# A change to a kernel

A Trainium2 kernel in raw Bass. Each change is traced through the code before it is run; then its result is given, and at the end why.

## The inputs

From the reference program:

~~~python
D_MODEL = 1024
BATCH = 1
SEQ = 4096
DEPTH = 1
DEC_BATCH = 8
DEC_SEQ = 16
PAST_LEN = 1024
CHUNK = 64
CONV_W = 4
LRU_WIDTH = 512
LRU_BLOCKS = 8
LRU_BLOCK = LRU_WIDTH // LRU_BLOCKS
LRU_C = 8.0
GDN_HEADS = 4
GDN_DK = 128
GDN_DV = 128
GDN_QK = GDN_HEADS * GDN_DK
GDN_V = GDN_HEADS * GDN_DV
GDN_CONV_CH = 2 * GDN_QK + GDN_V
MIX_WIDTH = LRU_WIDTH + GDN_V
IN_COLS = 2 * LRU_WIDTH + GDN_CONV_CH + GDN_V + 2 * GDN_HEADS
N_GROUPS = 4
EXPERTS_PER_GROUP = 8
N_EXPERTS = N_GROUPS * EXPERTS_PER_GROUP
TOP_K = 2
D_EXPERT = 256
ROW_BLOCK = 128
EPS = 1e-6
kernel_name = 'hybrid_rglru_gdn_hmoe_stream_step'
~~~

The reference program's inputs, by name, type and shape:

~~~text
x_prompt: float32 [1, 4096, 1024]
x_sample: float32 [8, 16, 1024]
state_lru_conv: float32 [1, 8, 3, 512]
state_lru_h: float32 [1, 8, 512]
state_gdn_conv: float32 [1, 8, 3, 1536]
state_gdn_S: float32 [1, 8, 4, 128, 128]
ln1_g: float32 [1, 1024]
ln2_g: float32 [1, 1024]
w_in: float32 [1, 1024, 3080]
lru_conv_w: float32 [1, 4, 512]
lru_conv_b: float32 [1, 512]
lru_wa: float32 [1, 8, 64, 64]
lru_ba: float32 [1, 512]
lru_wx: float32 [1, 8, 64, 64]
lru_bx: float32 [1, 512]
lru_lambda: float32 [1, 512]
gdn_conv_w: float32 [1, 4, 1536]
gdn_a_log: float32 [1, 4]
gdn_dt_bias: float32 [1, 4]
gdn_norm_g: float32 [1, 128]
w_out: float32 [1, 1024, 1024]
router_group_w: float32 [1, 1024, 4]
router_group_b: float32 [1, 4]
router_expert_w: float32 [1, 1024, 32]
router_expert_b: float32 [1, 32]
moe_w1: float32 [1, 32, 1024, 256]
moe_w3: float32 [1, 32, 1024, 256]
moe_w2: float32 [1, 32, 256, 1024]
final_g: float32 [1024]
~~~

## The kernel

This version passes the check below. Parts that the changes do not touch are left out, as marked.

~~~python
import concourse.bass as bass
from concourse import mybir
from contextlib import ExitStack
FP32 = mybir.dt.float32
I32 = mybir.dt.int32
U32 = mybir.dt.uint32
FP16 = mybir.dt.float16
ALU = mybir.AluOpType
ACT = mybir.ActivationFunctionType
AX = mybir.AxisListType
P = 128
D = 1024
KD = D // P
SEQ = 4096
SB, SL = 8, 16
GT = 4
GN = GT * P
HEADS = 4
LC = 4
QC = 12
CC = LC + QC
ZC = 4
FC = QC + ZC + LC
IN = 3080
NE, NGR, EPG = 32, 4, 8
FE = 256
EPS = 1e-6
# ... lines 28 to 34 stand in the diff
for _name, _w in (("ln1", KD), ("ln2", KD), ("cw", CC * 4), ("cb", LC), ("ba", LC), ("bx", LC), ("lam", LC),
                  ("alog", HEADS), ("dtb", HEADS), ("ng", 1), ("rb", NGR + NE), ("iota", NE),
                  ("stream", SB)):
    COLS[_name] = (_n, _n + _w)
    _n += _w
NCOL = _n
MATS = ["ident", "upto", "after", "upto_s", "after_s", "before", "ones"] + [f"level{s}" for s in LEVELS]
NMAT = len(MATS)
# ... lines 43 to 47 left out
class Steps:
    def __init__(self, sem, names, lead=1):
        self.sem, self.names, self.next, self.lead = sem, names, 0, lead
    def did(self, name):
        assert self.names[self.next] == name, (name, self.names[self.next])
        self.next = (self.next + 1) % len(self.names)
        return self.sem, 1
    def at(self, name, turn, back=0):
        n = len(self.names)
        return self.sem, turn * n + ((self.lead - back) * n + self.names.index(name) + 1)
    def begin(self, engine):
        engine.sem_inc(self.sem, self.lead * len(self.names))
def sequence():
    out = [("Y", 0), ("X", 0), ("Y", 1), ("X", 1), ("G", 0), ("Y", 2), ("X", 2), ("R", 0), ("G", 1), ("Y", 3), ("X", 3),
# ... lines 62 to 69 stand in the diff
    number = {s: n for n, s in enumerate(chunks)}
    NPB = 3
    column = {"X": 0, "Y": LC * P, "Q": 2 * LC * P, "Z": 2 * LC * P + QC * P}
    groups = SEQ // GN
    with ExitStack() as ctx:
        def sb(name, shape, dt=FP32):
            return ctx.enter_context(nc.sbuf_tensor(name, shape, dt))
        def sem(name):
# ... lines 78 to 84 stand in the diff
        ln16 = sb("ln16", [P, KD])
        junk = sb("junk", [P, D])
        win = sb("win", [P, 4, GN + 3])
        cv = sb("cv", [P, 4, GN])
        qo = sb("qo", [P, 4, GN])
        gy = sb("gy", [P, LC, GN])
# ... lines 91 to 96 left out
        gates = sb("gates", [P, 2, LC, P])
        ss = sb("ss", [P, GT])
        rs = sb("rs", [P, GT])
        neghalf = sb("neghalf", [P, GT])
        eps = sb("eps", [P, GT])
        carry = sb("carry", [P, CC, 3])
        carry_s = sb("carry_s", [P, CC, SB, 3])
        hl = sb("hl", [P, LC])
        hl_s = sb("hl_s", [P, LC, SB])
        sp8 = sb("sp8", [P, LC])
        nsp8 = sb("nsp8", [P, LC])
        nea = sb("nea", [P, HEADS])
        asum = sb("asum", [P, GT, HEADS])
        aabs = sb("aabs", [P, GT, HEADS])
        aexp = sb("aexp", [P, GT, HEADS])
        alog1 = sb("alog1", [P, GT, HEADS])
        amax = sb("amax", [P, GT, HEADS])
# ... lines 114 to 134 stand in the diff
        setup_in = sem("setup_in")
        gates_in = sem("gates_in")
        zeroed = sem("zeroed")
        gates_zero = sem("gates_zero")
        params = sem("params")
        x_in = [sem(f"x_in{t}") for t in range(GT)]
# ... lines 141 to 145 left out
        block = ctx.enter_context(nc.Block())
        @block.sync
        def _(sp):
            sp.dma_start(const[:, :, :], T["mats"]).then_inc(setup_in, 16)
            sp.dma_start(cols[:, :], T["cols"]).then_inc(setup_in, 16)
            sp.dma_start(carry_s[:, :, :, :], T["conv_s"]).then_inc(setup_in, 16)
            sp.dma_start(hl_s[:, :, :], T["h_s"]).then_inc(setup_in, 16)
            def load(g, n):
                for t in range(n):
                    sp.wait_ge(*pe_did.at(f"T{KD - 1}", g, back=1))
                    sp.dma_start(xt[:, t, :], T["x"][bass.ts(g * GT + t, P), :]).then_inc(x_in[t], 16)
            load(0, GT)
            for n, (c, w) in enumerate(wblocks):
# ... lines 159 to 167 left out
                if n >= 2:
                    sp.wait_ge(w_split, n - 1)
                sp.dma_start(stage[:, n % 2, :, 0:w], T["w_in"][:, :, c:c + w]).then_inc(weights_in[n % 2], 16)
# ... lines 171 to 175 left out
            done = 0
# ... lines 177 to 183 left out
            for dst, src in (("out_conv_p", carry[:, :, :]), ("out_h_p", hl[:, :]),
                             ("out_conv_s", carry_s[:, :, :, :]), ("out_h_s", hl_s[:, :, :])):
                sp.dma_start(T[dst], src).then_inc(states_out, 16)
            sp.wait_ge(states_out, 64)
        @block.gpsimd
        def _(pool):
# ... lines 190 to 194 left out
            def group(g, n):
                pool.wait_ge(*ss_did.at("ss", g))
                nc.gpsimd.tensor_tensor(ss[:, 0:n], ss[:, 0:n], eps[:, 0:n], ALU.add)
                pool.drain()
                pool.wait_ge(*xs_did.at("xs", g, back=1))
                nc.gpsimd.tensor_tensor(rs[:, 0:n], ss[:, 0:n], neghalf[:, 0:n], ALU.pow).then_inc(*rs_did.did("rs"))
# ... lines 201 to 203 left out
        @block.tensor
        def _(pe):
            pe_did.begin(pe)
            PARTS = ((w_hi, h_hi), (w_hi, h_lo), (w_lo, h_hi))
            pe.wait_ge(setup_in, 16 * 4)
            def group(g, nt, first=False):
# ... lines 210 to 221 stand in the diff
                    if kind in "YXQZ":
                        n = number[kind, m]
# ... lines 224 to 230 stand in the diff
                                ins = nc.tensor.matmul(pP[n % NPB][:, 0:N], w[:, k, c0:c0 + P], h[:, k, 0:N],
                                                       start=(k + i == 0), stop=(k == KD - 1 and i == 2))
                        ins.then_inc(*pe_did.did(f"{kind}{m}"))
                    elif kind == "G":
                        if first and m == 0:
                            pe.wait_ge(gates_in, 16 * 4 * LC)
                        pe.wait_ge(*dve_did.at(f"X{m}", g))
                        pe.wait_ge(*act_did.at(f"G{(m - 1) % LC}", g, back=int(m == 0)))
                        for b in range(2):
                            ins = nc.tensor.matmul(pG[b][:, 0:N], gates[:, b, m, :], cv[:, m, 0:N], start=True, stop=True)
# ... lines 241 to 247 stand in the diff
                            for k in range(KD):
                                for i, (w, h) in enumerate(PARTS):
                                    ins = nc.tensor.matmul(pB[:, t, :], h[:, k, t * P:(t + 1) * P],
                                                           w[:, k, IN - 2 * HEADS:IN],
                                                           start=(k + i == 0), stop=(k == KD - 1 and i == 2))
                        ins.then_inc(*pe_did.did("B0"))
            group(0, GT, first=True)
# ... lines 255 to 264 left out
        def _(act):
# ... lines 266 to 280 left out
            def norm(g, nt):
                for t in range(nt):
                    act.drain()
                    act.wait_ge(x_in[t], (g + 1) * 16)
                    if t == 0:
                        act.wait_ge(*rs_did.at("rs", g, back=1))
                    ins = nc.scalar.activation(junk[:, :], xt[:, t, :], ACT.Square, scale=D ** -0.5,
                                               accum_out=ss[:, t:t + 1])
                ins.then_inc(*ss_did.did("ss"))
            def split(n):
                c, w = wblocks[n]
                act.wait_ge(weights_in[n % 2], 16 * (n // 2 + 1))
                nc.scalar.activation(w_hi[:, :, c:c + w], stage[:, n % 2, :, 0:w], ACT.Copy, scale=W_SCALE
                                     ).then_inc(w_hi_ready, 1)
            def group(g, nt, stream, following, first=False):
# ... lines 296 to 308 stand in the diff
                        act.wait_ge(*pe_did.at(f"Y{m}", g))
                        act.wait_ge(*dve_did.at(f"R{m}", g, back=1))
                        nc.scalar.activation(gy[:, m, 0:N], pP[number[kind, m] % NPB][:, 0:N], ACT.Gelu_apprx_tanh,
                                             scale=PROJ).then_inc(*act_did.did(f"Y{m}"))
                    elif kind in "XQ":
                        c = m if kind == "X" else LC + m
                        o = (c - 4) % CC
                        act.wait_ge(*pe_did.at(f"{kind}{m}", g))
                        act.wait_ge(*dve_did.at(f"X{o}" if o < LC else f"Q{o - LC}", g, back=int(c < 4)))
                        nc.scalar.activation(window(c, 3, stream), shaped(pP[number[kind, m] % NPB][:, 0:N], stream),
                                             ACT.Copy, scale=PROJ).then_inc(*act_did.did(f"{kind}{m}"))
                    elif kind == "G":
                        act.drain()
                        act.wait_ge(*pe_did.at(f"G{m}", g))
                        act.wait_ge(*dve_did.at(f"R{(m - 2) % LC}", g, back=int(m < 2)))
                        nc.scalar.activation(rg[:, 0:N], pG[0][:, 0:N], ACT.Sigmoid, bias=col("ba", m))
# ... lines 325 to 327 left out
                        nc.scalar.activation(th[:, m % 2, 0:N], rg[:, 0:N], ACT.Tanh, scale=sp8[:, m:m + 1]
                                             ).then_inc(*act_did.did(f"G{m}"))
                    elif kind == "R":
                        act.wait_ge(*dve_did.at(f"G{m}", g))
                        nc.scalar.activation(th[:, m % 2, 0:N], th[:, m % 2, 0:N], ACT.Sqrt
                                             ).then_inc(*act_did.did(f"R{m}"))
                    elif kind == "O":
                        act.wait_ge(*dve_did.at(f"R{m}", g))
                        store(QC + ZC + m, oa[:, m % 2, 0:N], oa_out[m % 2])
                    elif kind == "S":
                        slot = m % 4
                        act.wait_ge(*dve_did.at(f"Q{m}", g))
                        act.wait_ge(qo_out[slot], g * 64 + (m // 4 + 1) * 16)
                        nc.scalar.activation(qo[:, slot, 0:N], cv[:, slot, 0:N], ACT.Silu).then_inc(*act_did.did(f"S{m}"))
                        act.drain()
                        store(m, qo[:, slot, 0:N], qo_out[slot])
                    elif kind == "Z":
                        act.wait_ge(*pe_did.at(f"Z{m}", g))
                        act.wait_ge(qo_out[m], g * 64 + 64)
                        nc.scalar.activation(qo[:, m, 0:N], pP[number[kind, m] % NPB][:, 0:N], ACT.Silu,
                                             scale=PROJ).then_inc(*act_did.did(f"Z{m}"))
                        act.drain()
                        store(QC + m, qo[:, m, 0:N], qo_out[m])
                    elif kind == "B":
                        act.wait_ge(*pe_did.at("B0", g))
                        act.wait_ge(*dve_did.at("Ba", g))
# ... lines 354 to 358 left out
                        nc.scalar.activation(alog1[:, 0:nt], aexp[:, 0:nt], ACT.Ln, bias=1.0).then_inc(*act_did.did("B0"))
            for s in qo_out:
                act.sem_inc(s, 16)
# ... lines 362 to 374 left out
        def _(dve):
            dve_did.begin(dve)
            xs_did.begin(dve)
            for s in oa_out:
                dve.sem_inc(s, 16)
# ... lines 380 to 383 left out
            def norm(g, nt):
                dve.wait_ge(*rs_did.at("rs", g))
                for t in range(nt):
                    ins = nc.vector.tensor_scalar(xt[:, t, :], xt[:, t, :], rs[:, t:t + 1], None, ALU.mult)
                ins.then_inc(*xs_did.did("xs"))
            def split(n):
                c, w = wblocks[n]
                dve.wait_ge(w_hi_ready, n + 1)
                nc.vector.scalar_tensor_tensor(w_lo[:, :, c:c + w], stage[:, n % 2, :, 0:w], W_SCALE,
                                               w_hi[:, :, c:c + w], ALU.mult, ALU.subtract).then_inc(w_split, 1)
            def group(g, nt, stream, following, first=False):
# ... lines 395 to 406 stand in the diff
                        c = m if kind == "X" else LC + m
                        slot = c % 4
                        cw = lambda j: col("cw", 4 * c + j)
                        old = shaped(win[:, slot, 0:SB * (SL + 3)], True)[:, :, 0:3] if stream else win[:, slot, 0:3]
                        new = shaped(win[:, slot, 0:SB * (SL + 3)], True)[:, :, SL:SL + 3] if stream else win[:, slot, N:N + 3]
                        dst = shaped(cv[:, slot, 0:N], stream)
                        dve.wait_ge(*act_did.at(f"{kind}{m}", g))
                        if c >= 8:
                            dve.wait_ge(*act_did.at(f"S{c - 8}", g))
                        elif c < 4:
                            dve.wait_ge(*act_did.at(f"S{QC - 4 + c}", g, back=1))
                        else:
                            dve.wait_ge(*pe_did.at(f"G{m}", g))
# ... lines 420 to 429 left out
                        ins.then_inc(*dve_did.did(f"{kind}{m}"))
                    elif kind == "G":
                        s = m % 2
                        dve.wait_ge(*act_did.at(f"G{m}", g))
# ... lines 434 to 436 left out
                        nc.vector.scalar_tensor_tensor(th[:, s, 0:N], asq[:, 0:N], 1.0, th[:, s, 0:N], ALU.add, ALU.mult
                                                       ).then_inc(*dve_did.did(f"G{m}"))
                    elif kind == "R":
                        s = m % 2
                        dve.wait_ge(*act_did.at(f"R{m}", g))
# ... lines 442 to 457 left out
                        dve.wait_ge(*act_did.at(f"Y{m}", g))
                        nc.vector.tensor_tensor(oa[:, s, 0:N], oa[:, s, 0:N], gy[:, m, 0:N], ALU.mult
                                                ).then_inc(*dve_did.did(f"R{m}"))
                    elif kind == "B":
# ... lines 462 to 464 left out
                        nc.vector.scalar_tensor_tensor(asum[:, 0:nt], pB[:, 0:nt, HEADS:], PROJ, dtb, ALU.mult, ALU.add
                                                       ).then_inc(*dve_did.did("Ba"))
                        dve.drain()
                        dve.wait_ge(*act_did.at("B0", g))
                        nc.vector.scalar_tensor_tensor(amax[:, 0:nt], asum[:, 0:nt], 0.0, alog1[:, 0:nt], ALU.max, ALU.add)
                        dve.drain()
                        nc.vector.tensor_tensor(gb[:, bass.ds(g * GT, nt), HEADS:], amax[:, 0:nt], neg, ALU.mult
                                                ).then_inc(*dve_did.did("B"))
# ... lines 473 to 481 left out
            nc.vector.tensor_copy(rs[:, 0:1], hl[:, 0:1]).then_inc(carries_ready, 1)
            dve.wait_ge(*ss_did.at("ss", groups))
            nc.vector.memset(junk[:, :], 0.0).then_inc(zeroed, 1)
MIX = """
# ... lines 486 to 510 left out
MIX = [tuple(s.split(".")) for s in MIX]
ENGINES = ("pe", "act", "dve", "pool")
def mix_phase(nc, T, gb, const, cols, eid, rank, wts, base):
    NT = tiles()
    H = HEADS
    with ExitStack() as ctx:
        def sb(name, shape, dt=FP32):
            return ctx.enter_context(nc.sbuf_tensor(name, shape, dt))
        def sem(name):
            return ctx.enter_context(nc.semaphore(name))
# ... lines 521 to 532 left out
        G = sb("G", [P, H, P])
# ... lines 534 to 545 left out
        S = sb("S", [P, H, P])
# ... lines 547 to 559 left out
        neghalf = sb("neghalf2", [P, 2 * H])
        eps = sb("eps2", [P, 2 * H])
# ... lines 562 to 592 left out
        XA, XB, XC, YA, YB, YC, YD, YE = [
            ctx.enter_context(nc.psum_tensor(f"bank{n}", [P, H, P], FP32)) for n in range(8)]
        flat = lambda b: b[:, :, :].rearrange("p h n -> p (h n)")
        done = {(st, e): Steps(sem(f"mix_{st}_{e}"), [n for a, n, b in MIX if a == st and b == e], lead=2)
# ... lines 597 to 614 left out
        def at(name, t, back=0):
            return owner[name].at(name, t, back)
# ... lines 617 to 645 left out
        def _(sp):
            def load(t, p):
                sp.wait_ge(*at("outA1", t, 2))
                sp.wait_ge(*at("mx", t, 2))
                sp.dma_start(ft[p][:, :, :], T["mixin"][:, :, bass.ts(t, P)]).then_inc(ft_in[p], 16)
                sp.wait_ge(*at("x2", t, 2))
                sp.dma_start(xr[p][:, :], T["x"][bass.ts(t, P), :]).then_inc(xr_in[p], 16)
# ... lines 653 to 663 left out
            sp.dma_start(T["out_S_p"], S[:, :, :]).then_inc(S_out, 16)
# ... lines 665 to 670 left out
        def _(pe):
            ident = mat("ident")
            def x_step(n, t, p, stream, did):
# ... lines 674 to 720 left out
                elif n[0] == "W":
# ... lines 722 to 726 left out
                    pe.wait_ge(*at(f"B{s}", t))
# ... lines 728 to 731 left out
                elif n[0] == "T":
# ... lines 733 to 736 left out
                    if s > 2:
                        pe.wait_ge(*at(f"Z{s // 2}c", t))
# ... lines 739 to 753 left out
            def y_step(n, t, p, stream, did):
                if n in ("KS", "QS"):
                    if n == "KS":
                        pe.wait_ge(*at("off", t, 2))
                        pe.wait_ge(*at("S", t, 1))
# ... lines 759 to 810 left out
                elif n == "oT":
                    pe.wait_ge(*at("S", t))
# ... lines 813 to 837 left out
                    nc.tensor.matmul(flat(YA)[:, 0:NE], mat("before"), OO[:, :], start=True, stop=True)
# ... lines 839 to 843 left out
        def _(act):
            def x_step(n, t, p, stream, did):
# ... lines 846 to 859 left out
                elif n == "ktc":
                    act.wait_ge(*at("dS", t, 2))
                    act.wait_ge(*at("kt", t))
                    nc.scalar.activation(ktok[p][:, :, :], XC[:, :, :], ACT.Copy).then_inc(*did(n))
# ... lines 864 to 870 left out
                elif n == "T1c":
                    act.wait_ge(*at("Z64", t, 1))
                    act.wait_ge(*at("T1", t))
                    nc.scalar.activation(Tm[:, :, :], XA[:, :, :], ACT.Copy).then_inc(*did(n))
                elif n[0] == "T":
                    act.drain()
                    act.wait_ge(*at(n[:-1], t))
                    nc.scalar.activation(Tm[:, :, :], XC[:, :, :], ACT.Copy).then_inc(*did(n))
                elif n == "Z64c":
                    act.wait_ge(*at("N", t, 2))
                    act.wait_ge(*at("Z64", t))
                    nc.scalar.activation(Zf[p][:, :, :], XA[:, :, :], ACT.Copy).then_inc(*did(n))
                elif n[0] == "Z":
                    act.drain()
                    act.wait_ge(*at(n[:-1], t))
                    nc.scalar.activation(Zm[:, :, :], XA[:, :, :], ACT.Copy).then_inc(*did(n))
            def y_step(n, t, p, stream, did):
# ... lines 888 to 893 left out
                elif n == "vh":
                    act.wait_ge(*at("N", t))
# ... lines 896 to 909 left out
                elif n == "st":
# ... lines 911 to 913 left out
                    act.dma_start(T["x2"][bass.ts(t, P), :], x2b[:, :]).then_inc(x2_out, 16)
                    nc.scalar.activation(junk[:, :], x2b[:, :], ACT.Square, scale=D ** -0.5, accum_out=s2[:, :]
                                         ).then_inc(*did(n))
                elif n == "sh":
                    act.wait_ge(*at("h2", t))
                    act.dma_start(T["h2"][bass.ts(t, P), :], h2b[:, :]).then_inc(h2_out, 16)
                    act.sem_inc(*did(n))
# ... lines 921 to 926 left out
        def _(pool):
# ... lines 928 to 930 left out
            def x_step(n, t, p, stream, did):
                if n == "rr":
                    pool.wait_ge(*at("sc", t, 1))
                    pool.wait_ge(*at("sse", t))
                    nc.gpsimd.tensor_tensor(rr[:, :], sse[:, :], neghalf[:, :], ALU.pow).then_inc(*did(n))
# ... lines 936 to 939 left out
                elif n[0] == "B":
                    s = int(n[1:])
                    pool.wait_ge(*at(f"W{s}", t, 1))
                    pool.wait_ge(*at("G", t))
                    nc.gpsimd.tensor_tensor(Bs[s][:, :, :], G[:, :, :], heads(mat(f"level{s}")), ALU.mult
                                            ).then_inc(*did(n))
            def y_step(n, t, p, stream, did):
# ... lines 947 to 954 left out
                elif n == "r2":
# ... lines 956 to 959 left out
                    nc.gpsimd.tensor_tensor(rs2[:, :], rs2[:, :], neghalf[:, 0:1], ALU.pow).then_inc(*did(n))
# ... lines 961 to 964 left out
                elif n == "sct":
                    pool.wait_ge(*at("off", t))
                    for k in range(2):
                        if k:
                            pool.wait_ge(ids_out, 32 * t + 16)
                        pool.sem_inc(scatters, 1)
# ... lines 971 to 973 left out
                    pool.sem_inc(*did(n))
            pool.wait_ge(weights_in, 16 * 3)
            pool.sem_inc(h2_out, 16)
# ... lines 977 to 980 left out
        def _(dve):
            def x_step(n, t, p, stream, did):
# ... lines 983 to 995 left out
                elif n == "sse":
# ... lines 997 to 999 left out
                    nc.vector.tensor_scalar(sse[:, :], flat(XB)[:, 0:2 * H], EPS, None, ALU.add).then_inc(*did(n))
# ... lines 1001 to 1030 left out
                elif n == "Z1":
# ... lines 1032 to 1035 left out
                    nc.vector.tensor_tensor(Zm[:, :, :], Bs[1][:, :, :], heads(mat("ident")), ALU.add).then_inc(*did(n))
                elif n[0] == "I":
                    dve.wait_ge(*at(f"W{n[1:]}", t))
                    nc.vector.tensor_tensor(WI[:, :, :], XB[:, :, :], heads(mat("ident")), ALU.add).then_inc(*did(n))
# ... lines 1040 to 1046 left out
            def y_step(n, t, p, stream, did):
# ... lines 1048 to 1060 left out
                elif n == "vd":
                    dve.wait_ge(*at("N", t))
# ... lines 1063 to 1087 left out
                elif n == "o":
# ... lines 1089 to 1091 left out
                    nc.vector.tensor_tensor(ob[:, :, :], YB[:, :, :], o1[:, :, :], ALU.add).then_inc(*did(n))
# ... lines 1093 to 1100 left out
                elif n == "x2":
# ... lines 1102 to 1106 left out
                    nc.vector.tensor_tensor(x2b[:, 512:], flat(YE), xr[p][:, 512:], ALU.add).then_inc(*did(n))
# ... lines 1108 to 1146 left out
                elif n == "r3":
# ... lines 1148 to 1159 left out
                    nc.vector.tensor_tensor(OO[:, :], O0[:, :], O1[:, :], ALU.add).then_inc(*did(n))
                    nc.vector.tensor_copy(wts[:, bass.ds(t, 1), :].rearrange("p a b -> p (a b)"), w2t[:, :])
                    nc.vector.tensor_copy(eid[:, bass.ds(t, 1), :].rearrange("p a b -> p (a b)"), e2[:, :])
                elif n == "off":
# ... lines 1164 to 1178 left out
                    for k in range(2):
                        ins = nc.vector.scalar_tensor_tensor(offs[k][:, :], e2[:, k:k + 1], float(NT * P), r2t[:, k:k + 1],
                                                             ALU.mult, ALU.add)
                    ins.then_inc(*did(n))
            nc.vector.memset(S[:, :, :], 0.0)
            nc.vector.memset(gw[:, :], 0.0)
            nc.vector.memset(base[:, :, :], 0.0)
            nc.vector.memset(gpad[:, :], -1e30)
            dve.sem_inc(x2_out, 16)
            dve.drain()
            program("dve", dve, x_step, y_step)
            dve.drain()
            nc.vector.tensor_copy(rjunk[:, 0:1], S[:, 0, 0:1]).then_inc(S_ready, 2)
EXPERTS = """
M.up.pe M.silu.act M.mul.dve
O.gT.pe O.gTc.act
T.T0.pe T.T1.pe T.T0c.act T.T1c.dve
# ... lines 1196 to 1202 stand in the diff
            return ctx.enter_context(nc.sbuf_tensor(name, shape, dt))
        cnt = sb("cnt", [P, NE], I32)
        nb = sb("nb", [P, NE])
        ones = sb("ones_r", [P, NE])
        end = sb("end", [P, NE])
        start = sb("start", [P, NE])
        hot = sb("hot", [P, 2 * NT, NE])
        first = sb("first", [P, 2 * NT])
        bi = sb("bi", [1, NB])
        past = sb("past", [1, NB, NE])
        be = sb("be", [1, NB])
        bs = sb("bs", [1, NB])
        lst = sb("lst", [1, NB])
        valid = sb("valid", [1, NB])
        bi_in = ctx.enter_context(nc.semaphore("bi_in"))
        block = ctx.enter_context(nc.Block())
# ... lines 1219 to 1224 stand in the diff
            iota = cols[:, COLS["iota"][0]:COLS["iota"][1]]
            v.tensor_scalar(cnt[:, :], base[:, 0, :], float(P - 1), None, ALU.add)
            v.memset(ones[:, :], 1.0)
            dve.drain()
            v.tensor_scalar(cnt[:, :], cnt[:, :], 7, None, ALU.logical_shift_right)
            dve.drain()
            v.tensor_copy(nb[:, :], cnt[:, :])
            dve.drain()
            v.tensor_tensor_scan(end[:, :], ones[:, :], nb[:, :], 0.0, ALU.mult, ALU.add)
# ... lines 1234 to 1237 left out
            v.tensor_tensor(hot[:, :, :], eid[:, :, :].rearrange("p t k -> p (t k)").unsqueeze(2).to_broadcast([P, 2 * NT, NE]),
# ... lines 1239 to 1256 left out
            v.tensor_copy(tabs["expert"][:, :], be[:, :])
            v.tensor_copy(tabs["end"][:, :], end[0:1, :])
            dve.drain()
            v.tensor_tensor(bs[:, :], bi[:, :], bs[:, :], ALU.subtract)
            v.tensor_scalar(lst[:, :], be[:, :], float(NT * P), -float(NE * NT * P), ALU.mult, ALU.add)
            v.tensor_scalar(tabs["slot"][:, :], tabs["expert"][:, :], 1, None, ALU.bitwise_and)
            dve.drain()
            v.scalar_tensor_tensor(lst[:, :], bs[:, :], float(P), lst[:, :], ALU.mult, ALU.add)
            dve.drain()
# ... lines 1266 to 1280 stand in the diff
        sil = [sb(f"sil{p}", [P, FE]) for p in range(2)]
        gu = [sb(f"gu{p}", [P, FE]) for p in range(2)]
        guT = [sb(f"guT{p}", [P, FE // P, P]) for p in range(2)]
        yb = [sb(f"yb{p}", [P, D]) for p in range(2)]
        TA, TB, M0, M1, GB, OA, OB = [ctx.enter_context(nc.psum_tensor(f"ebank{n}", [P, 512], FP32)) for n in range(7)]
# ... lines 1286 to 1292 stand in the diff
        y_out = [sem(f"y_out{p}") for p in range(2)]
        gathers = sem("gathers")
        def at(name, t, back=0):
            return owner[name].at(name, t, back)
        def turn(b, p):
            return (b - p) * 8 + 16
        def program(engine, begin, step):
            for key, d in done.items():
                if key[1] == engine:
                    d.begin(begin)
            def run(bt, bm, bo):
                for st, n, e in EXPERTS:
                    b = {"T": bt, "M": bm, "O": bo}[st]
                    if e == engine and b is not None:
                        step(n, b[0], b[1], done[st, e].did)
            run((0, 0), None, None)
            run((1, 1), (0, 0), None)
            with begin.Fori(0, (NB - 2) // 2) as pair:
                b = pair * 2
                run((b + 2, 0), (b + 1, 1), (b, 0))
                run((b + 3, 1), (b + 2, 0), (b + 1, 1))
            run(None, (NB - 1, 1), (NB - 2, 0))
            run(None, None, (NB - 1, 1))
# ... lines 1316 to 1334 stand in the diff
                where = pool.value_load(tabs["list"][0:1, bass.ds(b, 1)], min_val=0, max_val=NE * NT * P)
                pool.wait_ge(*at("T1", b, 2))
                pool.dma_start(idx[p][:, :], T["table"][bass.ds(where, P), :]).then_inc(idx_in[p], 16)
                pool.wait_ge(idx_in[p], turn(b, p))
                pool.sem_inc(gathers, 1)
                pool.indirect_dma_start(xb[p][:, :], None, T["h2"], bass.IndirectOffsetOnAxis(ap=idx[p][:, 0:1], axis=0)
                                        ).then_inc(rows_in[p], 16)
            with pool.Fori(0, NB // 2) as pair:
                fetch(pair * 2, 0)
                fetch(pair * 2 + 1, 1)
        @block.tensor
        def _(pe):
            ident = const[:, MATS.index("ident"), :]
# ... lines 1348 to 1389 left out
        def _(act):
            def step(n, b, p, did):
                if n == "T0c":
                    act.wait_ge(*at("up", b, 2))
                    act.wait_ge(*at("T0", b))
                    nc.scalar.activation(xT[p][:, 0:4, :].rearrange("p k n -> p (k n)"), TA[:, :], ACT.Copy).then_inc(*did(n))
# ... lines 1396 to 1404 left out
                elif n == "d0c":
                    act.wait_ge(y_out[p], turn(b, p))
                    act.wait_ge(*at("d0", b))
                    nc.scalar.activation(yb[p][:, 0:512], OA[:, :], ACT.Copy).then_inc(*did(n))
                elif n == "st":
                    act.wait_ge(*at("d0c", b))
                    act.wait_ge(*at("d1c", b))
                    act.dma_start(T["y"][bass.ts(b, P), :], yb[p][:, :]).then_inc(y_out[p], 16)
                    act.sem_inc(*did(n))
            for p in range(2):
                act.sem_inc(y_out[p], 16)
# ... lines 1416 to 1435 left out
def combine_phase(nc, T, dest, wts):
    NT = tiles()
    with ExitStack() as ctx:
        def sb(name, shape, dt=FP32):
            return ctx.enter_context(nc.sbuf_tensor(name, shape, dt))
        def sem(name):
            return ctx.enter_context(nc.semaphore(name))
        NS = 2
        final_row = sb("final_row", [P, D])
        at_row = [[sb(f"at_row{s}_{k}", [P, 1], I32) for k in range(2)] for s in range(NS)]
        yr = [[sb(f"yr{s}_{k}", [P, D]) for k in range(2)] for s in range(NS)]
        xx = [sb(f"xx{s}", [P, D]) for s in range(NS)]
        yo = [sb(f"yo{s}", [P, D]) for s in range(NS)]
        zo = [sb(f"zo{s}", [P, D]) for s in range(NS)]
        junk = sb("junk3", [P, D])
        ss = [sb(f"ss3_{s}", [P, 1]) for s in range(NS)]
# ... lines 1452 to 1463 stand in the diff
        def did(n):
            return done[n].did(n)
        def turn(t, p):
            return (t - p) * 8 + 16
        def every(engine, step):
            with engine.Fori(0, NT // 2) as pair:
                step(pair * 2, 0)
                step(pair * 2 + 1, 1)
            step(NT - 1, 0)
        @block.sync
        def _(sp):
            sp.dma_start(final_row[:, :], T["final_row"].to_broadcast([P, D])).then_inc(row_in, 16)
            def step(t, p):
                sp.wait_ge(*at("sum", t, 2))
                sp.dma_start(xx[p][:, :], T["x2"][bass.ts(t, P), :]).then_inc(x_in[p], 16)
            every(sp, step)
        @block.gpsimd
# ... lines 1481 to 1487 stand in the diff
                pool.wait_ge(*at("rows", t))
                pool.sem_inc(gathers, 1)
                for k in range(2):
                    pool.indirect_dma_start(yr[p][k][:, :], None, T["y"],
# ... lines 1492 to 1501 stand in the diff
                scale(pair * 2, 0)
                gather(pair * 2 + 2, 0)
                scale(pair * 2 + 1, 1)
                gather(pair * 2 + 3, 1)
            scale(NT - 3, 0)
            gather(NT - 1, 0)
            scale(NT - 2, 1)
            scale(NT - 1, 0)
# ... lines 1510 to 1521 stand in the diff
            for p in range(NS):
                act.sem_inc(out_done[p], 16)
            step(0, 0)
            with act.Fori(0, NT // 2) as pair:
                step(pair * 2 + 1, 1)
                store(pair * 2, 0)
                step(pair * 2 + 2, 0)
                store(pair * 2 + 1, 1)
# ... lines 1530 to 1533 left out
        def _(dve):
            for n in ("rows", "sum", "out"):
                done[n].begin(dve)
            def rows(t, p):
                for k in range(2):
                    ins = nc.vector.tensor_copy(at_row[p][k][:, :], dest[:, bass.ds(t * 2 + k, 1)])
                ins.then_inc(*did("rows"))
            def weight(t, k):
                return wts[:, bass.ds(t, 1), k:k + 1].rearrange("p a b -> p (a b)")
            def total(t, p):
                dve.wait_ge(*at("ss", t, 2))
# ... lines 1545 to 1548 left out
                nc.vector.scalar_tensor_tensor(yo[p][:, :], yr[p][1][:, :], weight(t, 1), yo[p][:, :], ALU.mult, ALU.add
                                               ).then_inc(*did("sum"))
            def out(t, p):
                dve.drain()
                dve.wait_ge(out_done[p], turn(t, p))
                dve.wait_ge(*at("rs", t))
# ... lines 1555 to 1570 left out
            with dve.Fori(0, NT // 2 - 1) as pair:
                pair_of(pair * 2, True)
            pair_of(NT - 3, False)
            out(NT - 1, 0)
def build(nc, T):
    with ExitStack() as ctx:
        gb = ctx.enter_context(nc.sbuf_tensor("gb", [P, tiles(), 2 * HEADS], FP32))
        const = ctx.enter_context(nc.sbuf_tensor("const", [P, NMAT, P], FP32))
        cols = ctx.enter_context(nc.sbuf_tensor("cols_sb", [P, NCOL], FP32))
        project_phase(nc, T, gb, const, cols)
        eid = ctx.enter_context(nc.sbuf_tensor("eid", [P, tiles(), 2], FP32))
        rank = ctx.enter_context(nc.sbuf_tensor("rank", [P, tiles(), 2], FP32))
        wts = ctx.enter_context(nc.sbuf_tensor("wts", [P, tiles(), 2], FP32))
        base = ctx.enter_context(nc.sbuf_tensor("base", [P, 2, NE], FP32))
        dest = ctx.enter_context(nc.sbuf_tensor("dest", [P, 2 * tiles()], I32))
# ... lines 1586 to 1593 stand in the diff
    i, j = np.arange(P)[:, None], np.arange(P)[None, :]
    same = i // SL == j // SL
    m = [i == j, i <= j, i > j, (i <= j) & same, (i > j) & same, i < j, i + j >= 0]
    m = [a.astype(np.float32) for a in m]
    for s in LEVELS:
        m.append(-((i // (2 * s) == j // (2 * s)) & (i // s < j // s)).astype(np.float32))
    return np.ascontiguousarray(np.stack(m, 1))
def kernel(**inputs):
# ... lines 1602 to 1605 left out
    NT = tiles()
    def chunks(v):
# ... lines 1608 to 1612 left out
    cols = {"ln1": chunks(a["ln1_g"][0]), "ln2": chunks(a["ln2_g"][0]), "cw": chunks(conv_w).reshape(P, -1),
# ... lines 1614 to 1620 left out
    w13 = np.concatenate([a["moe_w1"][0], a["moe_w3"][0]], 2).reshape(NE, KD, P, 2 * FE).transpose(0, 2, 1, 3)
    w2 = a["moe_w2"][0].reshape(NE, FE // P, P, D).transpose(0, 2, 1, 3)
# ... lines 1623 to 1644 left out
    T, feeds = {}, {}
# ... lines 1646 to 1648 left out
        T[name] = nc.dram_tensor("in_" + name, list(v.shape), mybir.dt.from_np(v.dtype), kind="ExternalInput").ap()
    for name, shape in outs.items():
        T[name] = nc.dram_tensor(name, list(shape), FP32, kind="ExternalOutput").ap()
    for name, (shape, dt) in scratch.items():
        T[name] = nc.dram_tensor(name, list(shape), dt).ap()
# ... lines 1654 to 1668 left out
~~~

## The check

Each version is built for the chip and then run in the instruction-level simulator with its race detector on. The run must end, and the outputs must be finite and agree with the reference within bounds. A version can fail by a data race, a semaphore race, a deadlock, NaN or inf, wrong values, a read of memory that it has not written, or a refusal by the build. The simulator fills memory that was never written with NaN and refuses most reads of bytes that still belong to an earlier tile. The race detector takes semaphore waits and drains, with what follows from them, as order. Queue order serves between TensorE's matmuls and transposes, except in the row-tile case below; on another engine it does not order a compute instruction's write after an earlier compute instruction's read, whatever the distance. It also counts as data races, when nothing orders them, two engines on one PSUM bank and 32-partition quadrant, reads included; two matmuls from different row tiles of one tiling mode into one bank and quadrant; and two Pool instructions in which different Q7 cores both read or both write the same 16 partitions, the cores being counted from each operand's start partition. A wait on an engine's compute instruction covers its earlier compute instructions. Most reads of SBUF or PSUM bytes last written under another tensor's name are refused, padding included.

## Change 1, to the kernel above

~~~diff
--- before.py
+++ after.py
@@ -28,7 +28,6 @@
 LEVELS = [1, 2, 4, 8, 16, 32, 64]
 W_SCALE, H_SCALE = 512.0, 16.0
 PROJ = 1.0 / (W_SCALE * H_SCALE)
-WB = P
 W13, W2 = KD * 2 * FE, (FE // P) * D
 COLS = {}
 _n = 0
@@ -62,8 +61,8 @@
            ("O", 0), ("R", 1), ("G", 2), ("Q", 0), ("O", 1), ("R", 2), ("G", 3), ("Q", 1), ("S", 0), ("O", 2), ("R", 3),
            ("Q", 2), ("S", 1), ("O", 3)]
     for m in range(3, QC):
-        out += [("Q", m), ("S", m - 1)] + [("N", 0)] * (m == 6)
-    return out + [("Z", 0), ("S", QC - 1), ("Z", 1), ("Z", 2), ("Z", 3), ("B", 0)]
+        out += [("Q", m), ("S", m - 1)] + [("N", 0)] * (m == 6) + [("B", 0)] * (m == 9)
+    return out + [("Z", 0), ("S", QC - 1), ("Z", 1), ("Z", 2), ("Z", 3)]
 def project_phase(nc, T, gb, const, cols):
     seq = sequence()
     chunks = [s for s in seq if s[0] in "YXQZ"]
@@ -78,7 +77,7 @@
             return ctx.enter_context(nc.semaphore(name))
         w_hi = sb("w_hi", [P, KD, IN], FP16)
         w_lo = sb("w_lo", [P, KD, IN], FP16)
-        stage = sb("stage", [P, 2, KD, WB])
+        stage = sb("stage", [P, 2, KD, P])
         xt = sb("xt", [P, GT, D])
         h_hi = sb("h_hi", [P, KD, GN], FP16)
         h_lo = sb("h_lo", [P, KD, GN], FP16)
@@ -114,21 +113,25 @@
         pT = [ctx.enter_context(nc.psum_tensor(f"pT{n}", [P, GN], FP32)) for n in range(2)]
         pP = [ctx.enter_context(nc.psum_tensor(f"pP{n}", [P, GN], FP32)) for n in range(NPB)]
         pG = [ctx.enter_context(nc.psum_tensor(f"pG{n}", [P, GN], FP32)) for n in range(2)]
+        turned = pT + pG
         pB = ctx.enter_context(nc.psum_tensor("pB", [P, GT, 2 * HEADS], FP32))
         ident = const[:, MATS.index("ident"), :]
         def col(name, n=0, w=1):
             return cols[:, COLS[name][0] + n:COLS[name][0] + n + w]
         pe_names = [f"T{k}" for k in range(KD)] + [f"{a}{b}" for a, b in seq if a in "YXQZGB"]
         act_names = [f"T{k}" for k in range(KD)] + [f"{a}{b}" for a, b in seq if a in "YXQZGRSB"]
-        dve_names = [f"L{k}" for k in range(KD)] + [{"B": "Ba"}.get(a, a) + (str(b) if a != "B" else "") for a, b in seq if a in "XGRQB"] + ["B"]
+        dve_names = [f"L{k}" for k in range(KD)] + [n for a, b in seq if a in "XGRQB"
+                                                   for n in (("Ba", "B") if a == "B" else (f"{a}{b}",))]
         pe_did = Steps(sem("project_pe"), pe_names)
         act_did = Steps(sem("project_act"), act_names)
         dve_did = Steps(sem("project_dve"), dve_names)
         ss_did = Steps(sem("norm_act"), ["ss"])
         rs_did = Steps(sem("norm_pool"), ["rs"])
         xs_did = Steps(sem("norm_dve"), ["xs"])
-        wblocks = [c * P for m in range(LC) for c in (LC + m, m)] + list(range(2 * LC * P, IN, WB))
-        wblocks = [(c, min(WB, IN - c)) for c in wblocks]
+        wblocks = [(column[a] + m * P, P) for a, m in chunks]
+        wblocks.insert(number["Q", 9] + 1, (IN - 2 * HEADS, 2 * HEADS))
+        block_of = {c: wblocks.index((column[c[0]] + c[1] * P, P)) for c in chunks}
+        block_of["B", 0] = number["Q", 9] + 1
         w_split = sem("w_split")
         w_hi_ready = sem("w_hi_ready")
         weights_in = [sem(f"weights_in{n}") for n in range(2)]
@@ -210,12 +213,14 @@
                 N = nt * P
                 pe.wait_ge(*xs_did.at("xs", g))
                 for k in range(KD):
-                    if k < 2:
-                        pe.wait_ge(*dve_did.at(f"L{k + KD - 2}", g, back=1))
+                    if k >= 4:
+                        pe.wait_ge(*dve_did.at(f"L{k - 4}", g))
+                    elif k >= 2:
+                        pe.wait_ge(*act_did.at(f"G{LC - 1}", g, back=1))
                     else:
-                        pe.wait_ge(*dve_did.at(f"L{k - 2}", g))
+                        pe.wait_ge(*dve_did.at(f"L{k + 4}", g, back=1))
                     for t in range(nt):
-                        ins = nc.tensor.transpose(pT[k % 2][:, t * P:(t + 1) * P], xt[:, t, k * P:(k + 1) * P], ident)
+                        ins = nc.tensor.transpose(turned[k % 4][:, t * P:(t + 1) * P], xt[:, t, k * P:(k + 1) * P], ident)
                     ins.then_inc(*pe_did.did(f"T{k}"))
                 pe.wait_ge(*dve_did.at(f"L{KD - 1}", g))
                 for kind, m in seq:
@@ -224,7 +229,7 @@
                         before = chunks[n - NPB]
                         pe.wait_ge(*act_did.at(f"{before[0]}{before[1]}", g, back=int(n < NPB)))
                         if first:
-                            pe.wait_ge(w_split, n + 1)
+                            pe.wait_ge(w_split, block_of[kind, m] + 1)
                         c0 = column[kind] + m * P
                         for k in range(KD):
                             for i, (w, h) in enumerate(PARTS):
@@ -241,7 +246,7 @@
                         ins.then_inc(*pe_did.did(f"G{m}"))
                     elif kind == "B":
                         if first:
-                            pe.wait_ge(w_split, len(wblocks))
+                            pe.wait_ge(w_split, block_of["B", 0] + 1)
                         pe.wait_ge(*dve_did.at("B", g, back=1))
                         pe.wait_ge(*act_did.at("B0", g, back=1))
                         for t in range(nt):
@@ -296,13 +301,13 @@
                 N = nt * P
                 for k in range(KD):
                     act.wait_ge(*pe_did.at(f"T{k}", g))
-                    nc.scalar.activation(h_hi[:, k, 0:N], pT[k % 2][:, 0:N], ACT.Copy, scale=ln16[:, k:k + 1]
+                    nc.scalar.activation(h_hi[:, k, 0:N], turned[k % 4][:, 0:N], ACT.Copy, scale=ln16[:, k:k + 1]
                                          ).then_inc(*act_did.did(f"T{k}"))
                 def store(chunk, src, done):
                     act.dma_start(T["mixin"][:, chunk, bass.ds(g * GN, N)], src).then_inc(done, 16)
                 for kind, m in seq:
-                    if first and number.get((kind, m), len(wblocks)) + 2 < len(wblocks):
-                        split(number[kind, m] + 2)
+                    if first and block_of.get((kind, m), len(wblocks)) + 2 < len(wblocks):
+                        split(block_of[kind, m] + 2)
                     if kind == "N" and following:
                         norm(g + 1, following)
                     elif kind == "Y":
@@ -395,12 +400,12 @@
                 N = nt * P
                 for k in range(KD):
                     dve.wait_ge(*act_did.at(f"T{k}", g))
-                    nc.vector.scalar_tensor_tensor(h_lo[:, k, 0:N], pT[k % 2][:, 0:N], ln16[:, k:k + 1],
+                    nc.vector.scalar_tensor_tensor(h_lo[:, k, 0:N], turned[k % 4][:, 0:N], ln16[:, k:k + 1],
                                                    h_hi[:, k, 0:N], ALU.mult, ALU.subtract).then_inc(*dve_did.did(f"L{k}"))
                 kept = carry_s if stream else carry
                 for kind, m in seq:
-                    if first and number.get((kind, m), len(wblocks)) + 2 < len(wblocks):
-                        split(number[kind, m] + 2)
+                    if first and block_of.get((kind, m), len(wblocks)) + 2 < len(wblocks):
+                        split(block_of[kind, m] + 2)
                     if kind == "N" and following:
                         norm(g + 1, following)
                     elif kind in "XQ":
@@ -1196,7 +1201,11 @@
 O.d0.pe O.d1.pe O.d0c.act O.d1c.dve O.st.act
 """.split()
 EXPERTS = [tuple(s.split(".")) for s in EXPERTS]
-def routing_phase(nc, T, cols, eid, rank, base, dest, tabs):
+def load_expert(engine, T, weights, e, p):
+    w13, w2, loaded = weights
+    for dst, src in ((w13, "w13"), (w2, "w2")):
+        engine.dma_start(dst[:, p, :], T[src][bass.ds(e, 1)].rearrange("a p n -> p (a n)")).then_inc(loaded[p], 16)
+def routing_phase(nc, T, cols, eid, rank, base, dest, tabs, weights):
     NT, NB = tiles(), blocks()
     with ExitStack() as ctx:
         def sb(name, shape, dt=FP32):
@@ -1219,6 +1228,8 @@
         @block.sync
         def _(sp):
             sp.dma_start(bi[:, :], T["block_iota"]).then_inc(bi_in, 16)
+            for p in range(2):
+                load_expert(sp, T, weights, p, p)
         @block.vector
         def _(dve):
             v = nc.vector
@@ -1266,15 +1277,14 @@
             v.tensor_tensor(lst[:, :], lst[:, :], valid[:, :], ALU.mult)
             dve.drain()
             v.tensor_scalar(tabs["list"][:, :], lst[:, :], float(NE * NT * P), None, ALU.add)
-def experts_phase(nc, T, const, tabs):
+def experts_phase(nc, T, const, tabs, weights):
     NT, NB = tiles(), blocks()
     with ExitStack() as ctx:
         def sb(name, shape, dt=FP32):
             return ctx.enter_context(nc.sbuf_tensor(name, shape, dt))
         def sem(name):
             return ctx.enter_context(nc.semaphore(name))
-        w13 = sb("w13", [P, 2, W13])
-        w2 = sb("w2", [P, 2, W2])
+        w13, w2, loaded = weights
         idx = [sb(f"idx{p}", [P, 1], I32) for p in range(2)]
         xb = [sb(f"rows{p}", [P, D]) for p in range(2)]
         xT = [sb(f"rowsT{p}", [P, KD, P]) for p in range(2)]
@@ -1286,7 +1296,6 @@
         done = {(st, e): Steps(sem(f"experts_{st}_{e}"), [n for a, n, b in EXPERTS if a == st and b == e], lead=2)
                 for st in "TMO" for e in ("pe", "act", "dve") if any(a == st and b == e for a, n, b in EXPERTS)}
         owner = {n: done[st, e] for st, n, e in EXPERTS}
-        loaded = [sem(f"expert_loaded{p}") for p in range(2)]
         ready = sem("expert_ready")
         idx_in = [sem(f"idx_in{p}") for p in range(2)]
         rows_in = [sem(f"rows_in{p}") for p in range(2)]
@@ -1316,19 +1325,18 @@
         block = ctx.enter_context(nc.Block())
         @block.sync
         def _(sp):
-            def load(e, p):
-                sp.dma_start(w13[:, p, :], T["w13"][bass.ds(e, 1)].rearrange("a p n -> p (a n)")).then_inc(loaded[p], 16)
-                sp.dma_start(w2[:, p, :], T["w2"][bass.ds(e, 1)].rearrange("a p n -> p (a n)")).then_inc(loaded[p], 16)
+            def arrived(e, p):
                 sp.wait_ge(loaded[p], (e - p) * 16 + 32)
                 sp.sem_inc(ready, 1)
-            load(0, 0)
-            load(1, 1)
+            arrived(0, 0)
+            arrived(1, 1)
             with sp.Fori(0, (NE - 2) // 2) as pair:
                 for p in range(2):
                     end = sp.value_load(tabs["end"][0:1, bass.ds(pair * 2 + p, 1)], min_val=0, max_val=NB)
                     sem_, value = at("d1", end, 1)
                     sp.wait_ge(sem_, value)
-                    load(pair * 2 + (2 + p), p)
+                    load_expert(sp, T, weights, pair * 2 + (2 + p), p)
+                    arrived(pair * 2 + (2 + p), p)
         @block.gpsimd
         def _(pool):
             def fetch(b, p):
@@ -1452,12 +1460,14 @@
         rs = [sb(f"rs3_{s}", [P, 1]) for s in range(NS)]
         neghalf = sb("neghalf3", [P, 1])
         eps = sb("eps3", [P, 1])
+        ms = [sb(f"ms3_{s}", [P, 1]) for s in range(NS)]
         row_in = sem("row_in")
+        eps_set = sem("eps_set")
         x_in = [sem(f"x2_in{s}") for s in range(NS)]
         y_in = [sem(f"y_in{s}") for s in range(NS)]
         out_done = [sem(f"out_done{s}") for s in range(NS)]
         gathers = sem("y_gathers")
-        done = {n: Steps(sem(f"combine_{n}"), [n], lead=2) for n in ("rows", "sum", "ss", "rs", "out")}
+        done = {n: Steps(sem(f"combine_{n}"), [n], lead=2) for n in ("rows", "sum", "ss", "ms", "rs", "out")}
         block = ctx.enter_context(nc.Block())
         def at(n, t, back=0):
             return done[n].at(n, t, back)
@@ -1481,7 +1491,7 @@
         def _(pool):
             done["rs"].begin(pool)
             nc.gpsimd.memset(neghalf[:, :], -0.5)
-            nc.gpsimd.memset(eps[:, :], EPS)
+            nc.gpsimd.memset(eps[:, :], EPS).then_inc(eps_set, 1)
             pool.drain()
             def gather(t, p):
                 pool.wait_ge(*at("sum", t, 2))
@@ -1492,10 +1502,8 @@
                                             bass.IndirectOffsetOnAxis(ap=at_row[p][k][:, 0:1], axis=0)).then_inc(y_in[p], 16)
             def scale(t, p):
                 pool.wait_ge(*at("out", t, 2))
-                pool.wait_ge(*at("ss", t))
-                nc.gpsimd.tensor_tensor(rs[p][:, :], ss[p][:, :], eps[:, :], ALU.add)
-                pool.drain()
-                nc.gpsimd.tensor_tensor(rs[p][:, :], rs[p][:, :], neghalf[:, :], ALU.pow).then_inc(*did("rs"))
+                pool.wait_ge(*at("ms", t))
+                nc.gpsimd.tensor_tensor(rs[p][:, :], ms[p][:, :], neghalf[:, :], ALU.pow).then_inc(*did("rs"))
             gather(0, 0)
             gather(1, 1)
             with pool.Fori(0, NT // 2 - 1) as pair:
@@ -1510,12 +1518,16 @@
         @block.scalar
         def _(act):
             done["ss"].begin(act)
+            done["ms"].begin(act)
+            act.wait_ge(eps_set, 1)
             def step(t, p):
                 act.drain()
                 act.wait_ge(*at("rs", t, 2))
                 act.wait_ge(*at("sum", t))
                 nc.scalar.activation(junk[:, :], yo[p][:, :], ACT.Square, scale=D ** -0.5, accum_out=ss[p][:, :]
                                      ).then_inc(*did("ss"))
+                act.drain()
+                nc.scalar.activation(ms[p][:, :], ss[p][:, :], ACT.Identity, bias=eps[:, 0:1]).then_inc(*did("ms"))
             def store(t, p):
                 act.wait_ge(*at("out", t))
                 act.dma_start(T["out_y"][bass.ts(t, P), :], zo[p][:, :]).then_inc(out_done[p], 16)
@@ -1586,8 +1598,12 @@
         tabs = {n: ctx.enter_context(nc.sbuf_tensor("tab_" + n, [1, w], I32))
                 for n, w in (("expert", blocks()), ("slot", blocks()), ("list", blocks()), ("end", NE))}
         mix_phase(nc, T, gb, const, cols, eid, rank, wts, base)
-        routing_phase(nc, T, cols, eid, rank, base, dest, tabs)
-        experts_phase(nc, T, const, tabs)
+        with ExitStack() as of_experts:
+            weights = (of_experts.enter_context(nc.sbuf_tensor("w13", [P, 2, W13], FP32)),
+                       of_experts.enter_context(nc.sbuf_tensor("w2", [P, 2, W2], FP32)),
+                       [of_experts.enter_context(nc.semaphore(f"expert_loaded{p}")) for p in range(2)])
+            routing_phase(nc, T, cols, eid, rank, base, dest, tabs, weights)
+            experts_phase(nc, T, const, tabs, weights)
         combine_phase(nc, T, dest, wts)
 def matrices():
     import numpy as np
~~~

### Trace

1. Hunks in order.
 - `WB` goes. `("B", 0)` moves in `sequence()` to after `("Q", 9), ("S", 8)`.
 - `stage` is [P,2,KD,P], the same size as before.
 - `turned = pT + pG` gives four transpose banks. `dve_names` places Ba and B at the position of B.
 - `wblocks` follows chunk order, with the 8-column block inserted after Q9. `block_of` is new.
 - PE waits for T0..T7 and the `w_split` thresholds change. ACT and DVE read `turned[k % 4]` and split by `block_of`.
 - `load_expert` is new. `w13`, `w2` and `loaded` are allocated in `build`; experts 0 and 1 load during routing.
 - Combine: new `ms`, `eps_set` and Steps "ms". The epsilon add moves from Pool to ACT, and Pool keeps only the pow.

2. Transpose banks: k=0..3 use pT0, pT1, pG0, pG1, and k=4..7 repeat them. Could PE overwrite a bank still being read?
 - T4..T7 wait for L0..L3 of the same group. Each L waited for its ACT T, so both readers are done.
 - T0 and T1 wait for L4 and L5 with `back=1`, the last users of pT0 and pT1.
 - T2 and T3 wait for ACT `G3` with `back=1`. The last writer of pG is G3, and its ACT step posts its semaphore only after the `rg` sigmoid from `pG[0]` and the unprinted lines 325 to 327.
 - Group 0: the G3 target is index+1, at most n, and `begin` supplies n.
 - G0 overwrites pG after L6 and L7. PE has passed `pe.wait_ge(*dve_did.at(f"L{KD - 1}", g))`, and L7's completion covers L6. That line closes it.

3. Do ACT and DVE meet in one bank? DVE L_k waits for ACT T_k, and ACT T_{k+4} needs PE T_{k+4}, which needs L_k. ACT T_{k+1} is in another bank. PSUM totals 2+3+2+1 = 8 banks, unchanged. The bits are no concern: each transpose overwrites, and G matmuls use `start=True`.

4. Can h_hi be overwritten while PE still reads it? ACT T0 of g+1 waits for PE T0 of g+1, which is issued after Z3 and B0 of g, and matmuls complete in program order. DVE's h_lo write follows ACT's T_k.

5. The moved B. DVE order is Q9, Ba, B, Q10, and `did` asserts names in that order. The code posts `"Ba"`, drains, waits for B0, then posts `"B"`, which fits. PE and ACT names are drawn from `seq` and follow too.
 - Cycle? ACT at B needs PE B0 and DVE Ba. DVE reaches Ba after Q9, which needs ACT Q9 and S5, both before ACT's B. ACT S8 needs DVE Q8. DVE B needs ACT B0. No cycle.
 - pB reuse: PE B0 waits for DVE B and ACT B0 with `back=1`.
 - `alog1`: ACT's next write follows the next Ba, which DVE issues after reading it in B. Lines 354 to 358 and 462 to 464 are unseen.

6. B's drains no longer stand between Q11 and the next group's L0 and X0. Does a DVE reuse of `win`, `cv` or `carry` lose its order?
 - X0 waits for ACT X0, which waited for DVE Q8 (c=0, o=12), the last user of slot 0. X3 likewise goes through Q11.
 - Q_m goes through c-4 of the same group, later than the previous group's carry write.
 - `cv` for c<4 waits for ACT S8..S11 with `back=1`.
 - At the tail, `rs` is overwritten by a copy after norm's reads of it. Those reads come at N, in Q6's place, and B's `dve.drain()` still follows. The carry DMA waits on `carries_ready`, posted by an instruction later than Q11.

7. Weight blocks. Chunks: Y and X use 0..7, Q0..Q11 use 8..19, Z0..Z3 use 20..23. Q9 is 17, so B's block is index 18 with columns 3072..3079. Z3 ends at 2560+512 = 3072. Q10 becomes 19, Q11 20, Z0 21, Z3 24, for 25 blocks.
 - Splits requested in `seq`: Y0→2, ..., Q8→18, Q9→19, B→20, Q10→21, Q11→22, Z0→23, Z1→24, Z2 none. Every block from 2 is taken once and in order.
 - PE thresholds: B needs 19, and split(18) is issued at Q8. Q10 needs 20, and split(19) is issued at Q9.
 - Block 20's DMA waits for `w_split` >= 19, satisfied by DVE's split(18) at Q8, before either engine reaches B. `stage` slot n%2 is refilled only after block n-2 has been split. No cycle and no early overwrite appears. Lines 159 to 167 and 171 to 175 are not printed.

8. Early expert loads. `w13` takes 2*4096*4 = 32 KiB and `w2` 2*2048*4 = 16 KiB. Beside the routing tensors (`hot` and `past` are small) that is far below the limit. The experts phase holds the same tensors as before.
 - Are the bytes still in use? Mix's block has ended before routing's begins. The DMA-completion waits at its tail are partly unprinted.
 - Do two DMAs on one semaphore let an early pass through? Each parity has exactly two in flight, and `arrived` asks for 32, both in full. Expert 2 asks for 2*16+32 = 64, and its loads are issued only after the 32 wait. No partial count can satisfy either.
 - The semaphores and tensors outlive the routing block because `of_experts` encloses both phases, so the names read are the names written. The WAR wait on `at("d1", end, 1)` still precedes each later load.
 - After the edit `ready` is still posted only after the wait.

9. Combine. ACT reads `eps` after `act.wait_ge(eps_set, 1)`, posted by Pool's memset. `eps[:, 0:1]` is a [P,1] bias, a legal form.
 - ACT `ss` to `ms` is a same-engine read after write; `act.drain()` stands between.
 - `ms[p]` at t=2: ACT first waited for `rs` with back 2, value 3, which is Pool's pow for t=0, so Pool's read is done. The same wait covers ACT's own old read of `ss[p]`, because that pow waited for `ms`.
 - Pool: `at("ms", t)` is t+3, and `begin` gives 2. Pool needs three posts for t=0, the third being ACT's Identity. `done["ms"].begin(act)` is present.
 - `rs[p]` is rewritten after `out` of t-2, which followed DVE's read. The removed Pool drain served only the add-to-pow pair. `neghalf` is ordered by the drain after the memsets.
 - DVE `total` still waits on "ss", posted by Square, the only reader of `yo` on ACT. Identity does not touch `yo`.
 - Values: sum/D + EPS, then power -0.5, as before.

10. Weighing. No printed line leaves an access unordered or a count short. The riskiest new access is the use of pG for T2/T3 and T6/T7, closed by the `G{LC - 1}` wait with `back=1` and by the L7 wait before the sequence. Next is the prefetch across phases, which rests on the end of mix's block. The forecast is that the version passes; the remaining doubt lies in unprinted lines.

Verdict before the run: it passes the check (chance of passing: 86 in 100).

### Result

The version passed the check.

## Why change 1 passed

A near version was refused by the build:

~~~text
ValueError: I-9996: Engine Pool is invalid for TensorScalarPtr instruction. Must be DVE. A scalar_tensor_tensor runs only on the Vector engine (DVE), and the compiler refuses the program. Use nc.vector.scalar_tensor_tensor
  line 1603, in build: combine_phase(nc, T, dest, wts)
  line 1488, in combine_phase: @block.gpsimd
  line 1510, in _: scale(pair * 2, 0)
  line 1505, in scale: nc.gpsimd.scalar_tensor_tensor(rs[p][:, :], ss[p][:, :], EPS, neghalf[:, :], ALU.add, ALU.pow
~~~

From that version to this one:

~~~diff
--- before.py
+++ after.py
@@ -1461,10 +1461,12 @@
         neghalf = sb("neghalf3", [P, 1])
         eps = sb("eps3", [P, 1])
+        ms = [sb(f"ms3_{s}", [P, 1]) for s in range(NS)]
         row_in = sem("row_in")
+        eps_set = sem("eps_set")
         x_in = [sem(f"x2_in{s}") for s in range(NS)]
         y_in = [sem(f"y_in{s}") for s in range(NS)]
         out_done = [sem(f"out_done{s}") for s in range(NS)]
         gathers = sem("y_gathers")
-        done = {n: Steps(sem(f"combine_{n}"), [n], lead=2) for n in ("rows", "sum", "ss", "rs", "out")}
+        done = {n: Steps(sem(f"combine_{n}"), [n], lead=2) for n in ("rows", "sum", "ss", "ms", "rs", "out")}
         block = ctx.enter_context(nc.Block())
         def at(n, t, back=0):
@@ -1490,5 +1492,5 @@
             done["rs"].begin(pool)
             nc.gpsimd.memset(neghalf[:, :], -0.5)
-            nc.gpsimd.memset(eps[:, :], EPS)
+            nc.gpsimd.memset(eps[:, :], EPS).then_inc(eps_set, 1)
             pool.drain()
             def gather(t, p):
@@ -1501,8 +1503,6 @@
             def scale(t, p):
                 pool.wait_ge(*at("out", t, 2))
-                pool.wait_ge(*at("ss", t))
-                pool.sem_inc(gathers, 1)
-                nc.gpsimd.scalar_tensor_tensor(rs[p][:, :], ss[p][:, :], EPS, neghalf[:, :], ALU.add, ALU.pow
-                                               ).then_inc(*did("rs"))
+                pool.wait_ge(*at("ms", t))
+                nc.gpsimd.tensor_tensor(rs[p][:, :], ms[p][:, :], neghalf[:, :], ALU.pow).then_inc(*did("rs"))
             gather(0, 0)
             gather(1, 1)
@@ -1519,4 +1519,6 @@
         def _(act):
             done["ss"].begin(act)
+            done["ms"].begin(act)
+            act.wait_ge(eps_set, 1)
             def step(t, p):
                 act.drain()
@@ -1525,4 +1527,6 @@
                 nc.scalar.activation(junk[:, :], yo[p][:, :], ACT.Square, scale=D ** -0.5, accum_out=ss[p][:, :]
                                      ).then_inc(*did("ss"))
+                act.drain()
+                nc.scalar.activation(ms[p][:, :], ss[p][:, :], ACT.Identity, bias=eps[:, 0:1]).then_inc(*did("ms"))
             def store(t, p):
                 act.wait_ge(*at("out", t))
~~~

The place nearest to failure is the reciprocal square root in `combine_phase`. The near version put both operations in one Pool instruction, `nc.gpsimd.scalar_tensor_tensor(rs[p][:, :], ss[p][:, :], EPS, neghalf[:, :], ALU.add, ALU.pow`, and the build stopped there: "Engine Pool is invalid for TensorScalarPtr instruction. Must be DVE". The deciding rule, that a `scalar_tensor_tensor` runs only on the Vector engine, comes from the message.

This version splits the pair. ACT adds epsilon with `ACT.Identity, bias=eps[:, 0:1]`; Pool keeps `nc.gpsimd.tensor_tensor(rs[p][:, :], ms[p][:, :], neghalf[:, :], ALU.pow)`, the form that the passing kernel already runs on Pool in the projection phase.

The split needs these orders, each with its line. `act.wait_ge(eps_set, 1)` follows Pool's memset. `act.drain()` stands between the accumulator write of `ss[p]` and its read; the Trainium skill's page "VectorE: DVE Perf Modes" reports a ScalarE accumulator output read stale as the next op's `scale` when nothing intervenes. `pool.wait_ge(*at("ms", t))` asks for t+3, and `begin` gives 2, so t=0 needs the first Identity. Reuse of `ms[p]` at t=2 waits for `rs` at 3, the pow of t=0. What would happen without any of these lines: not run.

On a chip. No chip run of this version is shown, and a pass in the simulator leaves that open.

The trace in hindsight. The forecast was right. Step 9 decided it: it followed `eps_set`, the drain, and the counts t+3 and 3, which recount correctly. Step 7's recount also holds: `("Q", 9)` is 17, the B block 18, 25 blocks in all. Step 9 tested the bias form on ACT but never asked which instruction kinds Pool accepts, the point on which the near version fell. Step 2 (the second `pG` read), step 5, step 6 (the wait on `carries_ready`), step 7 (the staging order) and step 8 (the tail of the mix phase) lean on left-out lines; the pass settles those doubts for the simulator and detector only.

To carry over. When an add and a power on Pool are fused or split, check that the engine accepts that instruction kind: `scalar_tensor_tensor` is refused on Pool. If one half moves to ACT, find the wait for a constant that another engine writes, the wait or explicit drain after the accumulator output, the wait of the engine that reads its result, and the wait before its result buffer is reused.
